# S5 and gated-LRU mixer block with grouped top-2 mixture of experts

A Trainium2 kernel in Tile, and a series of changes to it. Each change is traced through the code, then its result is given.

The kernel runs one block on 256 tokens: an RMS norm, an S5 branch in four chunks, a gated LRU branch in twelve heads, gated projections, a router and 32 experts. Each block of the projection, LRU gate and expert weights is loaded by DMA into `raw`, split by ScalarE and VectorE into a high and a low `F32R` tile (`whi`, `wlo`, four slots each), and multiplied by three TensorE products that accumulate in PSUM. The eight PSUM banks are shared out as four `acc`, two `mid` and two `aux` slots, and VectorE scans carry both recurrences in tiles of pool `mp`. Tokens are gathered by group into 128 slots with indirect DMA, and a second pass runs under `tc.If` when a group has more than 128 tokens. Order comes from the tracked reads and writes of each tile and from the release of slots and pool space; `high_priority` only shifts when ready work is taken.

## The inputs

The reference program's inputs, by name, type and shape:

~~~text
x: float32 [1, 256, 2048]
norm_mix_w: float32 [1, 2048]
w_in: float32 [1, 2048, 7680]
b_gate: float32 [1, 4096]
s5_lam_re: float32 [1, 32, 64]
s5_lam_im: float32 [1, 32, 64]
s5_log_step: float32 [1, 32]
s5_b_re: float32 [1, 32, 64, 16]
s5_b_im: float32 [1, 32, 64, 16]
s5_c_re: float32 [1, 32, 16, 64]
s5_c_im: float32 [1, 32, 16, 64]
s5_d: float32 [1, 512]
s5_w_glu: float32 [1, 512, 512]
s5_b_glu: float32 [1, 512]
lru_conv_w: float32 [1, 4, 1536]
lru_conv_b: float32 [1, 1536]
lru_w_a: float32 [1, 12, 128, 128]
lru_b_a: float32 [1, 1536]
lru_w_x: float32 [1, 12, 128, 128]
lru_b_x: float32 [1, 1536]
lru_lambda: float32 [1, 1536]
w_proj_s5: float32 [1, 512, 2048]
w_proj_lru: float32 [1, 1536, 2048]
w_out: float32 [1, 2048, 2048]
norm_ffn_w: float32 [1, 2048]
w_router_group: float32 [1, 2048, 4]
b_router_group: float32 [1, 4]
w_router_expert: float32 [1, 2048, 32]
b_router_expert: float32 [1, 32]
w_e_gate: float32 [1, 32, 2048, 256]
w_e_up: float32 [1, 32, 2048, 256]
w_e_down: float32 [1, 32, 256, 2048]
norm_final_w: float32 [2048]
~~~

## The kernel

This version passes the check below.

~~~python
import math
from contextlib import ExitStack
import concourse.bass as bass
import concourse.tile as tile
from concourse import mybir
from concourse.masks import make_identity
from concourse._compat import with_exitstack
F32 = mybir.dt.float32
F32R = mybir.dt.float32r
I32 = mybir.dt.int32
AF = mybir.ActivationFunctionType
ALU = mybir.AluOpType
AX = mybir.AxisListType
PSUM = bass.MemoryType.PSUM
DRAM = bass.MemoryType.DRAM
P = 128
T = 256
D = 2048
KD = 16
HEADS = 12
EPS = 1e-6
MAGIC = 12582912.0
LN2_HI = 0.693359375
LN2_LO = -2.12194440e-4
TWO_PI = (6.28125, 0.0019350051879882812, 2.0 * math.pi - 6.28125 - 0.0019350051879882812)
C_NMIX, C_BGATE, C_S5D, C_BGLU, C_CONVW, C_CONVB, C_BA, C_BX, C_LAM, C_NFFN, C_LRE, C_LIM, C_LST, C_END = (
    0, 16, 48, 52, 56, 104, 116, 128, 140, 152, 168, 184, 200, 216)
@with_exitstack
def block_kernel(
    ctx: ExitStack,
    tc: tile.TileContext,
    x: bass.AP,
    prm_d: bass.AP,
    s5bc_d: bass.AP,
    wr_d: bass.AP,
    br_d: bass.AP,
    wfin_d: bass.AP,
    w_in: bass.AP,
    w_ax: bass.AP,
    w_glu: bass.AP,
    w_ps5: bass.AP,
    w_plru: bass.AP,
    w_out: bass.AP,
    w_exp: bass.AP,
    out: bass.AP,
):
    nc = tc.nc
    V, A, G, PE = nc.vector, nc.scalar, nc.gpsimd, nc.tensor
    AHEAD = 4000
    const = ctx.enter_context(tc.tile_pool(name="const", bufs=1))
    units = ctx.enter_context(tc.tile_pool(name="units", bufs=1))
    psum = ctx.enter_context(tc.tile_pool(name="psum", bufs=1, space=PSUM))
    dram = ctx.enter_context(tc.tile_pool(name="dram", bufs=1, space=DRAM))
    x1_d = dram.tile([T, D], F32, name="x1_d")
    uid = [0]
    def nm(s):
        uid[0] += 1
        return f"{s}_{uid[0]}"
    def acc_bank():
        return psum.tile([P, 512], F32, tag="acc", bufs=4, name=nm("acc"))
    def mid_bank():
        return psum.tile([P, 512], F32, tag="mid", bufs=2, name=nm("mid"))
    def aux_bank():
        return psum.tile([P, 512], F32, tag="aux", bufs=2, name=nm("aux"))
    ident = const.tile([P, P], F32, name="ident")
    make_identity(nc, ident)
    prm = const.tile([P, C_END], F32, name="prm")
    mhalf = const.tile([P, 2], F32, name="mhalf")
    V.memset(mhalf, -0.5)
    def col(c, i=0):
        return prm[:, c + i:c + i + 1]
    def split(src, n, pool=units):
        hi = pool.tile([P, 1024], F32R, tag="whi", bufs=4, name=nm("whi"))
        lo = pool.tile([P, 1024], F32R, tag="wlo", bufs=4, name=nm("wlo"))
        with tc.high_priority(AHEAD):
            A.activation(hi[:, :n], src, AF.Copy)
            V.tensor_tensor(lo[:, :n], src, hi[:, :n].bitcast(F32), op=ALU.subtract)
        return hi, lo
    def mm3(ps, whi, wlo, ahi, alo, first, last):
        PE.matmul(ps, whi, ahi, start=first, stop=False)
        PE.matmul(ps, whi, alo, start=False, stop=False)
        PE.matmul(ps, wlo, ahi, start=False, stop=last)
    def mm3w(ps, ahi, alo, whi, wlo, first, last):
        PE.matmul(ps, ahi, whi, start=first, stop=False)
        PE.matmul(ps, alo, whi, start=False, stop=False)
        PE.matmul(ps, ahi, wlo, start=False, stop=last)
    def rsqrt_small(pool, v, n, tag):
        r = pool.tile([P, n], F32, name=nm(tag))
        t = pool.tile([P, n], F32, name=nm(tag))
        G.tensor_tensor(r, v, mhalf[:, :n], op=ALU.pow)
        V.tensor_tensor(t, r, r, op=ALU.mult)
        V.tensor_tensor(t, t, v, op=ALU.mult)
        V.tensor_scalar(t, t, -0.5, 1.5, op0=ALU.mult, op1=ALU.add)
        V.tensor_tensor(r, r, t, op=ALU.mult)
        return r
    left = ExitStack()
    right = ExitStack()
    brp = left.enter_context(tc.tile_pool(name="brp", bufs=1, reuse_waits="tile"))
    mraw = left.enter_context(tc.tile_pool(name="mraw", bufs=1, reuse_waits="tile"))
    hp = right.enter_context(tc.tile_pool(name="hp", bufs=1, side="right", reuse_waits="tile"))
    tb_ = right.enter_context(tc.tile_pool(name="tb_", bufs=1, side="right", reuse_waits="tile"))
    br_hi = brp.tile([P, KD, T], F32R, name="br_hi")
    br_lo = brp.tile([P, KD, T], F32R, name="br_lo")
    hT_hi = hp.tile([P, KD, T], F32R, name="hT_hi")
    hT_lo = hp.tile([P, KD, T], F32R, name="hT_lo")
    part = hp.tile([P, KD, T], F32, name="part")
    def load_unit(src, n):
        raw = mraw.tile([P, 2048], F32, tag="raw", bufs=3, name=nm("raw"))
        with tc.high_priority(AHEAD):
            nc.sync.dma_start(raw[:, :n], src)
        return raw
    with tc.tile_pool(name="xp", bufs=1, side="right", reuse_waits="tile") as xp:
        xt = xp.tile([P, 2, D], F32, name="xt")
        sq = xp.tile([P, D], F32, name="sq")
        for h in range(2):
            nc.sync.dma_start(xt[:, h, :], x[h * P:(h + 1) * P, :])
            if h == 0:
                nc.gpsimd.dma_start(prm, prm_d)
        ss = xp.tile([P, 2], F32, name="ss")
        for h in range(2):
            A.activation(sq, xt[:, h, :], AF.Square, accum_out=ss[:, h:h + 1])
            vv = xp.tile([P, 1], F32, name=nm("vv"))
            V.tensor_scalar(vv, ss[:, h:h + 1], 1.0 / D, EPS, op0=ALU.mult, op1=ALU.add)
            r = rsqrt_small(xp, vv, 1, "rs")
            V.tensor_scalar(xt[:, h, :], xt[:, h, :], r, None, op0=ALU.mult)
        for k2 in range(KD // 2):
            ps = acc_bank()
            for kk in range(2):
                k = 2 * k2 + kk
                for h in range(2):
                    PE.transpose(ps[:, kk * T + h * P: kk * T + (h + 1) * P], xt[:, h, k * P:(k + 1) * P], ident)
                src = ps[:, kk * T:(kk + 1) * T]
                A.activation(hT_hi[:, k, :], src, AF.Copy, scale=col(C_NMIX, k))
                V.scalar_tensor_tensor(hT_lo[:, k, :], src, col(C_NMIX, k), hT_hi[:, k, :].bitcast(F32),
                                       op0=ALU.mult, op1=ALU.subtract)
    wks = ExitStack()
    wk = wks.enter_context(tc.tile_pool(name="wk", bufs=1, side="right", reuse_waits="tile"))
    half_b = tb_.tile([P, C_LAM - C_BGATE], F32, name="half_b")
    V.tensor_scalar(half_b, prm[:, C_BGATE:C_LAM], 0.5, None, op0=ALU.mult)
    def hcol(c, i=0):
        c = c - C_BGATE
        return half_b[:, c + i:c + i + 1]
    def exp_parts(z, n, tag):
        t = lambda s, dt=F32: wk.tile([P, n], dt, name=nm(tag + s))
        zc, kf, r, q = t("zc"), t("kf"), t("r"), t("q")
        V.tensor_scalar(zc, z, 88.0, -87.0, op0=ALU.min, op1=ALU.max)
        V.tensor_scalar(kf, zc, math.log2(math.e), MAGIC, op0=ALU.mult, op1=ALU.add)
        V.tensor_scalar(kf, kf, MAGIC, None, op0=ALU.subtract)
        V.scalar_tensor_tensor(r, kf, -LN2_HI, zc, op0=ALU.mult, op1=ALU.add)
        V.scalar_tensor_tensor(r, kf, -LN2_LO, r, op0=ALU.mult, op1=ALU.add)
        V.tensor_scalar(q, r, 1.0 / math.factorial(8), None, op0=ALU.mult)
        for k in range(7, 0, -1):
            V.scalar_tensor_tensor(q, q, 1.0 / math.factorial(k), r, op0=ALU.add, op1=ALU.mult)
        ei, eo = t("ei", I32), t("eo", I32)
        V.tensor_scalar(ei, kf, 127.0, None, op0=ALU.add)
        V.tensor_scalar(eo, ei, 23, None, op0=ALU.logical_shift_left)
        return eo.bitcast(F32), q
    zin = wk.tile([P, 28], F32, name="zin")
    V.tensor_copy(zin[:, 0:16], prm[:, C_LST:C_LST + 16])
    V.tensor_scalar(zin[:, 16:28], prm[:, C_LAM:C_LAM + 12], -1.0, None, op0=ALU.mult)
    V.tensor_tensor(zin[:, 16:28], zin[:, 16:28], prm[:, C_LAM:C_LAM + 12], op=ALU.min)
    E0, q0 = exp_parts(zin, 28, "e0")
    ex = wk.tile([P, 28], F32, name="ex")
    V.scalar_tensor_tensor(ex, q0, 1.0, E0, op0=ALU.add, op1=ALU.mult)
    step = ex[:, 0:16]
    ey = ex[:, 16:28]
    lw = wk.tile([P, 12], F32, name="lw")
    lw2 = wk.tile([P, 12], F32, name="lw2")
    sp = wk.tile([P, 12], F32, name="sp")
    V.tensor_scalar(lw, ey, 2.0, None, op0=ALU.add)
    V.reciprocal(lw, lw)
    V.tensor_tensor(lw, lw, ey, op=ALU.mult)
    V.tensor_tensor(lw2, lw, lw, op=ALU.mult)
    V.tensor_scalar(sp, lw2, 2.0 / 17, None, op0=ALU.mult)
    for k in (15, 13, 11, 9, 7, 5, 3):
        V.scalar_tensor_tensor(sp, sp, 2.0 / k, lw2, op0=ALU.add, op1=ALU.mult)
    V.scalar_tensor_tensor(sp, sp, 2.0, lw, op0=ALU.add, op1=ALU.mult)
    nl = wk.tile([P, 12], F32, name="nl")
    V.tensor_scalar(nl, prm[:, C_LAM:C_LAM + 12], -1.0, 0.0, op0=ALU.mult, op1=ALU.max)
    V.tensor_tensor(sp, sp, nl, op=ALU.add)
    sp2 = tb_.tile([P, 12], F32, name="sp2")
    sp4n = tb_.tile([P, 12], F32, name="sp4n")
    V.tensor_scalar(sp2, sp, 2.0, None, op0=ALU.mult)
    V.tensor_scalar(sp4n, sp, -4.0, None, op0=ALU.mult)
    t16 = lambda s: wk.tile([P, 16], F32, name=nm(s))
    lre, lim = prm[:, C_LRE:C_LRE + 16], prm[:, C_LIM:C_LIM + 16]
    zr, th = t16("zr"), t16("th")
    V.tensor_tensor(zr, lre, step, op=ALU.mult)
    V.tensor_tensor(th, lim, step, op=ALU.mult)
    E1, q1 = exp_parts(zr, 16, "e1")
    rho, rm1 = tb_.tile([P, 16], F32, name="rho"), t16("rm1")
    V.scalar_tensor_tensor(rho, q1, 1.0, E1, op0=ALU.add, op1=ALU.mult)
    V.tensor_tensor(rm1, q1, E1, op=ALU.mult)
    V.scalar_tensor_tensor(rm1, E1, -1.0, rm1, op0=ALU.add, op1=ALU.add)
    kt, hx, y2, sn, cs = t16("kt"), t16("hx"), t16("y2"), t16("sn"), t16("cs")
    V.tensor_scalar(kt, th, 1.0 / (2 * math.pi), MAGIC, op0=ALU.mult, op1=ALU.add)
    V.tensor_scalar(kt, kt, MAGIC, None, op0=ALU.subtract)
    V.scalar_tensor_tensor(hx, kt, -TWO_PI[0], th, op0=ALU.mult, op1=ALU.add)
    V.scalar_tensor_tensor(hx, kt, -TWO_PI[1], hx, op0=ALU.mult, op1=ALU.add)
    V.scalar_tensor_tensor(hx, kt, -TWO_PI[2], hx, op0=ALU.mult, op1=ALU.add)
    V.tensor_scalar(hx, hx, 0.5, None, op0=ALU.mult)
    V.tensor_tensor(y2, hx, hx, op=ALU.mult)
    V.tensor_scalar(sn, y2, 1.0 / math.factorial(13), None, op0=ALU.mult)
    V.tensor_scalar(cs, y2, 1.0 / math.factorial(12), None, op0=ALU.mult)
    for i, k in enumerate((11, 9, 7, 5, 3)):
        s = -1.0 if i % 2 == 0 else 1.0
        V.scalar_tensor_tensor(sn, sn, s / math.factorial(k), y2, op0=ALU.add, op1=ALU.mult)
        V.scalar_tensor_tensor(cs, cs, s / math.factorial(k - 1), y2, op0=ALU.add, op1=ALU.mult)
    V.scalar_tensor_tensor(sn, sn, 1.0, hx, op0=ALU.add, op1=ALU.mult)
    V.tensor_scalar(cs, cs, 1.0, None, op0=ALU.add)
    omc, nre, nim, den = t16("omc"), t16("nre"), t16("nim"), t16("den")
    cre, cim, ta, tb = t16("cre"), t16("cim"), t16("ta"), t16("tb")
    LOC = 17
    loc_c = tb_.tile([P, 16, LOC], F32, name="loc_c")
    loc_s = tb_.tile([P, 16, LOC], F32, name="loc_s")
    blk_c = tb_.tile([P, 16, LOC], F32, name="blk_c")
    blk_s = tb_.tile([P, 16, LOC], F32, name="blk_s")
    V.tensor_tensor(omc, sn, sn, op=ALU.mult)
    V.tensor_scalar(omc, omc, 2.0, None, op0=ALU.mult)
    V.tensor_scalar(loc_c[:, :, 1], omc, -1.0, 1.0, op0=ALU.mult, op1=ALU.add)
    V.scalar_tensor_tensor(loc_s[:, :, 1], sn, 2.0, cs, op0=ALU.mult, op1=ALU.mult)
    V.tensor_tensor(nre, rho, omc, op=ALU.mult)
    V.tensor_tensor(nre, rm1, nre, op=ALU.subtract)
    V.tensor_tensor(nim, rho, loc_s[:, :, 1], op=ALU.mult)
    V.tensor_tensor(den, lre, lre, op=ALU.mult)
    V.tensor_tensor(ta, lim, lim, op=ALU.mult)
    V.tensor_tensor(den, den, ta, op=ALU.add)
    V.reciprocal(den, den)
    V.tensor_tensor(ta, nre, lre, op=ALU.mult)
    V.tensor_tensor(tb, nim, lim, op=ALU.mult)
    V.tensor_tensor(ta, ta, tb, op=ALU.add)
    V.tensor_tensor(cre, ta, den, op=ALU.mult)
    V.tensor_tensor(ta, nim, lre, op=ALU.mult)
    V.tensor_tensor(tb, nre, lim, op=ALU.mult)
    V.tensor_tensor(ta, ta, tb, op=ALU.subtract)
    V.tensor_tensor(cim, ta, den, op=ALU.mult)
    bt = tb_.tile([P, 4, 2, P], F32, name="bt")
    cp = tb_.tile([P, 16, 2, 32], F32, name="cp")
    if True:
        s5bc = wk.tile([P, 4, 16, 16], F32, name="s5bc")
        nc.gpsimd.dma_start(s5bc, s5bc_d)
        bpad = wk.tile([P, 2, 16, 32], F32, name="bpad")
        G.memset(bpad, 0.0)
        G.memset(cp, 0.0)
        b1 = wk.tile([P, 16, 16], F32, name="b1")
        b2 = wk.tile([P, 16, 16], F32, name="b2")
        creb = cre[:, :, None].to_broadcast([P, 16, 16])
        cimb = cim[:, :, None].to_broadcast([P, 16, 16])
        for ri in range(2):
            V.tensor_tensor(b1, s5bc[:, ri], creb, op=ALU.mult)
            V.tensor_tensor(b2, s5bc[:, 1 - ri], cimb, op=ALU.mult)
            for j in range(2):
                pr = slice(64 * j, 64 * j + 64)
                V.tensor_tensor(bpad[pr, ri, :, 16 * j:16 * j + 16], b1[pr], b2[pr],
                                op=ALU.subtract if ri == 0 else ALU.add)
                V.tensor_scalar(cp[pr, :, ri, 16 * j:16 * j + 16], s5bc[pr, 2 + ri],
                                1.0 if ri == 0 else -1.0, None, op0=ALU.mult)
        for c in range(4):
            ps = aux_bank()
            for ri in range(2):
                PE.transpose(ps[:, ri * P:(ri + 1) * P],
                             bpad[:, ri, 4 * c:4 * c + 4, :].rearrange("p s i -> p (s i)"), ident)
            A.activation(bt[:, c], ps[:, :2 * P].rearrange("p (r n) -> p r n", r=2), AF.Copy)
    pt1 = wk.tile([P, 16, 8], F32, name="pt1")
    pt2 = wk.tile([P, 16, 8], F32, name="pt2")
    def powers(tc_, ts_):
        V.memset(tc_[:, :, 0], 1.0)
        V.memset(ts_[:, :, 0], 0.0)
        n = 1
        while n < 16:
            bc = tc_[:, :, n:n + 1].to_broadcast([P, 16, n])
            bs = ts_[:, :, n:n + 1].to_broadcast([P, 16, n])
            ac, as_ = tc_[:, :, 1:n + 1], ts_[:, :, 1:n + 1]
            oc, os_ = tc_[:, :, n + 1:2 * n + 1], ts_[:, :, n + 1:2 * n + 1]
            p1, p2 = pt1[:, :, :n], pt2[:, :, :n]
            V.tensor_tensor(p1, ac, bc, op=ALU.mult)
            V.tensor_tensor(p2, as_, bs, op=ALU.mult)
            V.tensor_tensor(oc, p1, p2, op=ALU.subtract)
            V.tensor_tensor(p1, ac, bs, op=ALU.mult)
            V.tensor_tensor(p2, as_, bc, op=ALU.mult)
            V.tensor_tensor(os_, p1, p2, op=ALU.add)
            n *= 2
    powers(loc_c, loc_s)
    V.tensor_copy(blk_c[:, :, 1], loc_c[:, :, 16])
    V.tensor_copy(blk_s[:, :, 1], loc_s[:, :, 16])
    powers(blk_c, blk_s)
    rho16 = t16("rho16")
    V.tensor_tensor(rho16, rho, rho, op=ALU.mult)
    for _ in range(3):
        V.tensor_tensor(rho16, rho16, rho16, op=ALU.mult)
    d_loc = tb_.tile([P, 16, 16], F32, name="d_loc")
    d_blk = tb_.tile([P, 16, 16], F32, name="d_blk")
    V.tensor_copy(d_loc, rho[:, :, None].to_broadcast([P, 16, 16]))
    V.tensor_copy(d_blk, rho16[:, :, None].to_broadcast([P, 16, 16]))
    V.memset(d_loc[:, :, 0], 0.0)
    V.memset(d_blk[:, :, 0], 0.0)
    wks.close()
    mps = ExitStack()
    mp = mps.enter_context(tc.tile_pool(name="mp", bufs=1, side="right", reuse_waits="tile"))
    def in_unit(u):
        raw = load_unit(w_in[u], 2048)
        ps = acc_bank()[:, :T]
        for hf in range(2):
            hi, lo = split(raw[:, hf * 1024:(hf + 1) * 1024], 1024)
            for kk in range(8):
                k = hf * 8 + kk
                cs_ = slice(kk * P, (kk + 1) * P)
                mm3(ps, hi[:, cs_], lo[:, cs_], hT_hi[:, k, :], hT_lo[:, k, :], k == 0, k == KD - 1)
        return ps
    uT = tb_.tile([P, 4, T], F32, name="uT")
    def s5_chunk(c):
        yps[c] = aux_bank()
        SB = 2
        for sb in range(4 // SB):
            bz = mp.tile([P, 2, SB, T], F32, tag="bz", bufs=2, name=nm("bz"))
            gz = mp.tile([P, 2, SB, T], F32, tag="gz", bufs=2, name=nm("gz"))
            s0 = 4 * c + sb * SB
            for i in range(SB):
                s = s0 + i
                q = s % 4
                rows = slice(32 * q, 32 * q + 32)
                ps = mid_bank()
                for ri in range(2):
                    PE.matmul(ps[:, ri * T:(ri + 1) * T], bt[rows, c, ri, :], uT[rows, c, :], start=True, stop=True,
                              tile_position=(32 * q, 0))
                p3 = ps.rearrange("p (r j t) -> p r j t", r=2, t=16)
                lc = loc_c[:, s, None, 0:16].to_broadcast([P, 16, 16])
                ls = loc_s[:, s, None, 0:16].to_broadcast([P, 16, 16])
                tt = mp.tile([P, 2, T], F32, tag="st", bufs=3, name=nm("st"))
                ttv = tt.rearrange("p r (j t) -> p r j t", t=16)
                bzv = bz[:, :, i, :].rearrange("p r (j t) -> p r j t", t=16)
                V.tensor_tensor(ttv[:, 0], p3[:, 1], ls, op=ALU.mult)
                V.tensor_tensor(ttv[:, 1], p3[:, 0], ls, op=ALU.mult)
                V.tensor_tensor(bzv[:, 0], p3[:, 0], lc, op=ALU.mult)
                V.tensor_tensor(bzv[:, 1], p3[:, 1], lc, op=ALU.mult)
                V.tensor_tensor(bz[:, 0, i, :], bz[:, 0, i, :], tt[:, 0], op=ALU.add)
                V.tensor_tensor(bz[:, 1, i, :], bz[:, 1, i, :], tt[:, 1], op=ALU.subtract)
            d3 = mp.tile([P, SB * T], F32, tag="d3", bufs=2, name=nm("d3"))
            A.activation(d3.rearrange("p (s j t) -> p s j t", s=SB, t=16),
                         d_loc[:, s0:s0 + SB, None, :].to_broadcast([P, SB, 16, 16]), AF.Copy)
            bz4 = bz.rearrange("p r s (j t) -> p r s j t", t=16)
            gz4 = gz.rearrange("p r s (j t) -> p r s j t", t=16)
            def scan():
                for ri in range(2):
                    V.tensor_tensor_scan(gz[:, ri].rearrange("p s t -> p (s t)"), d3,
                                         bz[:, ri].rearrange("p s t -> p (s t)"), 0.0, op0=ALU.mult, op1=ALU.add)
            scan()
            w = lambda: mp.tile([P, SB, 16], F32, tag="cw", bufs=8, name=nm("cw"))
            bc, bs = blk_c[:, s0:s0 + SB, 0:16], blk_s[:, s0:s0 + SB, 0:16]
            gr, gi = gz4[:, 0, :, :, 15], gz4[:, 1, :, :, 15]
            t1, t2, yr, yi, vr, vi = w(), w(), w(), w(), w(), w()
            V.tensor_tensor(yr, gr, bc, op=ALU.mult)
            V.tensor_tensor(t1, gi, bs, op=ALU.mult)
            V.tensor_tensor(yi, gi, bc, op=ALU.mult)
            V.tensor_tensor(t2, gr, bs, op=ALU.mult)
            V.tensor_tensor(yr, yr, t1, op=ALU.add)
            V.tensor_tensor(yi, yi, t2, op=ALU.subtract)
            fl = lambda t: t.rearrange("p s j -> p (s j)")
            db = fl(d_blk[:, s0:s0 + SB, :])
            V.tensor_tensor_scan(fl(vr), db, fl(yr), 0.0, op0=ALU.mult, op1=ALU.add)
            V.tensor_tensor_scan(fl(vi), db, fl(yi), 0.0, op0=ALU.mult, op1=ALU.add)
            bc, bs = blk_c[:, s0:s0 + SB, 1:16], blk_s[:, s0:s0 + SB, 1:16]
            v_r, v_i = vr[:, :, 0:15], vi[:, :, 0:15]
            t1, t2, yr, yi = w(), w(), w(), w()
            t1, t2, yr, yi = t1[:, :, 0:15], t2[:, :, 0:15], yr[:, :, 0:15], yi[:, :, 0:15]
            V.tensor_tensor(yr, v_r, bc, op=ALU.mult)
            V.tensor_tensor(t1, v_i, bs, op=ALU.mult)
            V.tensor_tensor(yi, v_i, bc, op=ALU.mult)
            V.tensor_tensor(t2, v_r, bs, op=ALU.mult)
            V.tensor_tensor(yr, yr, t1, op=ALU.subtract)
            V.tensor_tensor(yi, yi, t2, op=ALU.add)
            rb = rho[:, s0:s0 + SB, None].to_broadcast([P, SB, 15])
            V.tensor_tensor(yr, yr, rb, op=ALU.mult)
            V.tensor_tensor(yi, yi, rb, op=ALU.mult)
            V.tensor_tensor(bz4[:, 0, :, 1:16, 0], bz4[:, 0, :, 1:16, 0], yr, op=ALU.add)
            V.tensor_tensor(bz4[:, 1, :, 1:16, 0], bz4[:, 1, :, 1:16, 0], yi, op=ALU.add)
            scan()
            lc = loc_c[:, s0:s0 + SB, None, 0:16].to_broadcast([P, SB, 16, 16])
            ls = loc_s[:, s0:s0 + SB, None, 0:16].to_broadcast([P, SB, 16, 16])
            tr = mp.tile([P, SB, T], F32, tag="st", bufs=3, name=nm("so"))
            ti = mp.tile([P, SB, T], F32, tag="st", bufs=3, name=nm("so"))
            V.tensor_tensor(tr.rearrange("p s (j t) -> p s j t", t=16), gz4[:, 1], ls, op=ALU.mult)
            V.tensor_tensor(ti.rearrange("p s (j t) -> p s j t", t=16), gz4[:, 0], ls, op=ALU.mult)
            V.tensor_tensor(bz4[:, 0], gz4[:, 0], lc, op=ALU.mult)
            V.tensor_tensor(bz4[:, 1], gz4[:, 1], lc, op=ALU.mult)
            V.tensor_tensor(bz[:, 0], bz[:, 0], tr, op=ALU.subtract)
            V.tensor_tensor(bz[:, 1], bz[:, 1], ti, op=ALU.add)
            for i in range(SB):
                s = s0 + i
                q = s % 4
                for ri in range(2):
                    PE.matmul(yps[c][32 * q:32 * q + 32, :T], cp[:, s, ri, :], bz[:, ri, i, :],
                              start=(ri == 0), stop=(ri == 1), tile_position=(0, 32 * q))
        V.scalar_tensor_tensor(uT[:, c, :], uT[:, c, :], col(C_S5D, c), yps[c][:, :T], op0=ALU.mult, op1=ALU.add)
    yps = {}
    for c in range(4):
        ps = in_unit(c)
        with tc.high_priority(AHEAD):
            A.activation(uT[:, c, :], ps, AF.Copy)
    s5_chunk(0)
    for h in range(HEADS):
        ps = in_unit(16 + h)
        with tc.high_priority(AHEAD):
            A.activation(part[:, 4 + h, :], ps, AF.Gelu_apprx_tanh)
    s5_chunk(1)
    def lru_head(h, ps_in, whi, wlo, off):
        lt = lambda tag, n=T, dt=F32, bufs=1: mp.tile([P, n], dt, tag=tag, bufs=bufs, name=nm(tag))
        xc = lt("xc", bufs=3)
        with tc.high_priority(AHEAD):
            A.activation(xc, ps_in, AF.Identity, bias=col(C_CONVB, h), scale=col(C_CONVW, 36 + h))
            for k in range(3):
                n = T - 3 + k
                V.scalar_tensor_tensor(xc[:, 3 - k:], ps_in[:, :n], col(C_CONVW, 12 * k + h), xc[:, 3 - k:],
                                       op0=ALU.mult, op1=ALU.add)
        xh, xl = lt("xh", dt=F32R), lt("xl", dt=F32R)
        A.activation(xh, xc, AF.Copy)
        V.tensor_tensor(xl, xc, xh.bitcast(F32), op=ALU.subtract)
        ps = mid_bank()
        for w in range(2):
            cs_ = slice(off + w * P, off + (w + 1) * P)
            mm3(ps[:, w * T:(w + 1) * T], whi[:, cs_], wlo[:, cs_], xh, xl, True, True)
        tr, ti = lt("tr", bufs=3), lt("ti", bufs=3)
        A.activation(tr, ps[:, :T], AF.Tanh, bias=hcol(C_BA, h), scale=0.5)
        A.activation(ti, ps[:, T:], AF.Tanh, bias=hcol(C_BX, h), scale=0.5)
        p_, a_ = lt("p", bufs=3), lt("a", bufs=3)
        A.activation(p_, tr, AF.Tanh, bias=sp2[:, h:h + 1], scale=sp2[:, h:h + 1])
        A.activation(a_, tr, AF.Exp, bias=sp4n[:, h:h + 1], scale=sp4n[:, h:h + 1])
        return ti, tr, p_, a_, xc
    def lru_tail(h, ti, tr, p_, a_, xc):
        lt = lambda tag, n=T, dt=F32, bufs=1: mp.tile([P, n], dt, tag=tag, bufs=bufs, name=nm(tag))
        t_ = lt("t")
        V.scalar_tensor_tensor(t_, a_, 1.0, p_, op0=ALU.add, op1=ALU.mult)
        V.scalar_tensor_tensor(t_, t_, -2.0, p_, op0=ALU.add, op1=ALU.mult)
        A.activation(p_, p_, AF.Sqrt, scale=0.25)
        A.activation(a_, t_, AF.Copy, bias=1.0)
        V.scalar_tensor_tensor(p_, t_, 2.0, p_, op0=ALU.add, op1=ALU.mult)
        V.memset(p_[:, 0:1], 0.5)
        V.scalar_tensor_tensor(ti, ti, 1.0, xc, op0=ALU.add, op1=ALU.mult)
        V.tensor_tensor(ti, ti, p_, op=ALU.mult)
        V.tensor_tensor_scan(tr, a_, ti, 0.0, op0=ALU.mult, op1=ALU.add)
        V.tensor_tensor(tr, tr, part[:, 4 + h, :], op=ALU.mult)
        A.activation(br_hi[:, 4 + h, :], tr, AF.Copy)
        V.tensor_tensor(br_lo[:, 4 + h, :], tr, br_hi[:, 4 + h, :].bitcast(F32), op=ALU.subtract)
    def gate_lru(d):
        ps = in_unit(44 + d)
        with tc.high_priority(AHEAD):
            A.activation(part[:, d, :], ps, AF.Tanh, bias=hcol(C_BGATE, 16 + d), scale=0.5)
    for h4 in range(3):
        wax = None
        for i2 in range(2):
            st = []
            for i in (2 * i2, 2 * i2 + 1):
                ps = in_unit(4 + 4 * h4 + i)
                if wax is None:
                    raw = load_unit(w_ax[h4], 1024)
                    wax = split(raw[:, :1024], 1024)
                st.append(lru_head(4 * h4 + i, ps, *wax, 256 * i))
            for i in range(2):
                lru_tail(4 * h4 + 2 * i2 + i, *st[i])
                gate_lru(4 * h4 + 2 * i2 + i)
    s5_chunk(2)
    for d in range(HEADS, KD):
        gate_lru(d)
    s5_chunk(3)
    for d in range(KD):
        raw = load_unit(w_plru[d], 1536)
        ps = acc_bank()[:, :T]
        for hf in range(2):
            hi, lo = split(raw[:, hf * 768:(hf + 1) * 768], 768)
            for kk in range(6):
                k = hf * 6 + kk
                cs_ = slice(kk * P, (kk + 1) * P)
                mm3(ps, hi[:, cs_], lo[:, cs_], br_hi[:, 4 + k, :], br_lo[:, 4 + k, :], k == 0, k == HEADS - 1)
        V.scalar_tensor_tensor(part[:, d, :], part[:, d, :], 1.0, ps, op0=ALU.add, op1=ALU.mult)
    y_hi = mp.tile([P, 4, T], F32R, tag="bz", bufs=2, name="y_hi")
    y_lo = mp.tile([P, 4, T], F32R, tag="gz", bufs=2, name="y_lo")
    A.activation(uT, uT, AF.Gelu_apprx_tanh)
    A.activation(y_hi, uT, AF.Copy)
    V.tensor_tensor(y_lo, uT, y_hi.bitcast(F32), op=ALU.subtract)
    raw = load_unit(w_glu, 2048)
    for hf in range(2):
        hi, lo = split(raw[:, hf * 1024:(hf + 1) * 1024], 1024)
        for oo in range(2):
            o = 2 * hf + oo
            ps = acc_bank()[:, :T]
            for k in range(4):
                cs_ = slice((oo * 4 + k) * P, (oo * 4 + k + 1) * P)
                mm3(ps, hi[:, cs_], lo[:, cs_], y_hi[:, k, :], y_lo[:, k, :], k == 0, k == 3)
            tg = hp.tile([P, T], F32, tag="tg", bufs=2, name=nm("tg"))
            A.activation(tg, ps, AF.Tanh, bias=hcol(C_BGLU, o), scale=0.5)
            V.scalar_tensor_tensor(tg, tg, 1.0, uT[:, o, :], op0=ALU.add, op1=ALU.mult)
            A.activation(br_hi[:, o, :], tg, AF.Copy, scale=0.5)
            V.scalar_tensor_tensor(br_lo[:, o, :], tg, 0.5, br_hi[:, o, :].bitcast(F32), op0=ALU.mult, op1=ALU.subtract)
    mps.close()
    mxp = left.enter_context(tc.tile_pool(name="mxp", bufs=1, reuse_waits="tile"))
    mx_hi = mxp.tile([P, 4, T], F32R, name="mx_hi")
    mx_lo = mxp.tile([P, 4, T], F32R, name="mx_lo")
    def mg(d):
        if d < HEADS:
            return br_hi[:, 4 + d, :], br_lo[:, 4 + d, :]
        return mx_hi[:, d - HEADS, :], mx_lo[:, d - HEADS, :]
    for d4 in range(4):
        raw = load_unit(w_ps5[d4], 2048)
        for hf in range(2):
            hi, lo = split(raw[:, hf * 1024:(hf + 1) * 1024], 1024)
            for dd in range(2):
                d = 4 * d4 + 2 * hf + dd
                ps = acc_bank()[:, :T]
                for k in range(4):
                    cs_ = slice((dd * 4 + k) * P, (dd * 4 + k + 1) * P)
                    mm3(ps, hi[:, cs_], lo[:, cs_], br_hi[:, k, :], br_lo[:, k, :], k == 0, k == 3)
                pg = in_unit(28 + d)
                tg = hp.tile([P, T], F32, tag="tg", bufs=2, name=nm("tg"))
                A.activation(tg, pg, AF.Tanh, bias=hcol(C_BGATE, d), scale=0.5)
                V.scalar_tensor_tensor(tg, tg, 1.0, ps, op0=ALU.add, op1=ALU.mult)
                V.tensor_tensor(tg, tg, part[:, d, :], op=ALU.add)
                mh, ml = mg(d)
                A.activation(mh, tg, AF.Copy, scale=0.5)
                V.scalar_tensor_tensor(ml, tg, 0.5, mh.bitcast(F32), op0=ALU.mult, op1=ALU.subtract)
    right.close()
    eraw = ctx.enter_context(tc.tile_pool(name="eraw", bufs=1, side="right", reuse_waits="tile"))
    rp = ExitStack()
    rt = rp.enter_context(tc.tile_pool(name="rt", bufs=1, side="right", reuse_waits="tile"))
    EB = 4
    def load_exp(e, part_):
        raw = eraw.tile([P, 4096], F32, tag="eraw", bufs=EB, name=nm("eraw"))
        with tc.high_priority(AHEAD):
            nc.sync.dma_start(raw, w_exp[e][:, part_ * 4096:(part_ + 1) * 4096])
        return raw
    x1 = rt.tile([P, 2, D], F32, name="x1")
    for h in range(2):
        nc.sync.dma_start(x1[:, h, :], x[h * P:(h + 1) * P, :])
    wr = rt.tile([P, KD, 36], F32, name="wr")
    nc.sync.dma_start(wr, wr_d)
    V.tensor_tensor(wr, wr, prm[:, C_NFFN:C_NFFN + KD, None].to_broadcast([P, KD, 36]), op=ALU.mult)
    rbias = rt.tile([P, 36], F32, name="rbias")
    nc.sync.dma_start(rbias, br_d.to_broadcast([P, 36]))
    ss1 = rt.tile([P, 2, 4], F32, name="ss1")
    lgT = mid_bank()
    for nb in range(4):
        ps = [acc_bank() for _ in range(2)]
        for kg in range(4):
            raw = load_unit(w_out[nb, kg], 2048)
            for hf in range(2):
                hi, lo = split(raw[:, hf * 1024:(hf + 1) * 1024], 1024)
                for kk in range(2):
                    k = 4 * kg + 2 * hf + kk
                    cs_ = slice(kk * 512, (kk + 1) * 512)
                    mh, ml = mg(k)
                    for h in range(2):
                        ts_ = slice(h * P, (h + 1) * P)
                        mm3w(ps[h], mh[:, ts_], ml[:, ts_], hi[:, cs_], lo[:, cs_], k == 0, k == KD - 1)
        ns = slice(nb * 512, (nb + 1) * 512)
        xT = rt.tile([P, 4, T], F32, tag="xT", bufs=2, name=nm("xT"))
        for h in range(2):
            V.tensor_tensor(x1[:, h, ns], ps[h], x1[:, h, ns], op=ALU.add)
            sqt = rt.tile([P, 512], F32, tag="sqt", bufs=2, name=nm("sqt"))
            A.activation(sqt, x1[:, h, ns], AF.Square, accum_out=ss1[:, h, nb:nb + 1])
            nc.sync.dma_start(x1_d[h * P:(h + 1) * P, ns], x1[:, h, ns])
            pt = aux_bank()
            for kk in range(4):
                PE.transpose(pt[:, kk * P:(kk + 1) * P], x1[:, h, nb * 512 + kk * P: nb * 512 + (kk + 1) * P], ident)
            V.tensor_copy(xT[:, :, h * P:(h + 1) * P], pt.rearrange("p (k t) -> p k t", k=4))
        for kk in range(4):
            k = 4 * nb + kk
            PE.matmul(lgT[:36, :T], wr[:, k, :], xT[:, kk, :], start=(k == 0), stop=(k == KD - 1))
    left.close()
    mo = ctx.enter_context(tc.tile_pool(name="mo", bufs=1, reuse_waits="tile"))
    wfin = mo.tile([P, D], F32, name="wfin")
    nc.gpsimd.dma_start(wfin, wfin_d.to_broadcast([P, D]))
    iota4 = mo.tile([P, 4], F32, name="iota4")
    G.iota(iota4, [[1, 4]], base=-64, channel_multiplier=0, allow_small_or_imprecise_dtypes=True)
    iota8 = mo.tile([P, 8], F32, name="iota8")
    G.iota(iota8, [[1, 8]], base=-64, channel_multiplier=0, allow_small_or_imprecise_dtypes=True)
    iotag = mo.tile([P, 4, P], F32, name="iotag")
    G.iota(iotag, [[256, 4], [1, P]], base=-64 * 256, channel_multiplier=0, allow_small_or_imprecise_dtypes=True)
    ones = mo.tile([P, P], F32, name="ones")
    V.memset(ones, 1.0)
    tri = mo.tile([P, P], F32, name="tri")
    G.affine_select(tri, ones, pattern=[[1, P]], compare_op=ALU.is_gt, fill=0.0, base=0, channel_multiplier=-1)
    val = mo.tile([P, 2, 10], F32, name="val")
    for h in range(2):
        G.iota(val[:, h, 0:1], [[1, 1]], base=1 + h * P, channel_multiplier=1, allow_small_or_imprecise_dtypes=True)
    ssum = mo.tile([P, 2], F32, name="ssum")
    V.tensor_reduce(ssum, ss1, axis=AX.X, op=ALU.add)
    V.tensor_scalar(ssum, ssum, 1.0 / D, EPS, op0=ALU.mult, op1=ALU.add)
    rstd = rsqrt_small(mo, ssum, 2, "rr")
    V.tensor_copy(val[:, :, 1], rstd)
    lgs = mo.tile([36, T], F32, name="lgs")
    A.activation(lgs, lgT[:36, :T], AF.Copy)
    lps = aux_bank()
    lg = mo.tile([P, 2, 36], F32, name="lg")
    for h in range(2):
        PE.transpose(lps[:, h * 36:(h + 1) * 36], lgs[:, h * P:(h + 1) * P], ident[:36, :36])
    for h in range(2):
        V.scalar_tensor_tensor(lg[:, h, :], lps[:, h * 36:(h + 1) * 36], rstd[:, h:h + 1], rbias,
                               op0=ALU.mult, op1=ALU.add)
    def bc(ap2, n):
        return ap2[:, :, None].to_broadcast([P, 2, n])
    def first_max(src, n, iota, tag):
        m = mo.tile([P, 2], F32, name=nm(tag + "m"))
        V.tensor_reduce(m, src, axis=AX.X, op=ALU.max)
        eq = mo.tile([P, 2, n], F32, name=nm(tag + "e"))
        V.tensor_tensor(eq, src, bc(m, n), op=ALU.is_equal)
        io = iota[:, None, :].to_broadcast([P, 2, n])
        V.scalar_tensor_tensor(eq, eq, -64.0, io, op0=ALU.mult, op1=ALU.add)
        ix = mo.tile([P, 2], F32, name=nm(tag + "i"))
        V.tensor_reduce(ix, eq, axis=AX.X, op=ALU.min)
        V.tensor_scalar(ix, ix, 64.0, None, op0=ALU.add)
        oh = mo.tile([P, 2, n], F32, name=nm(tag + "o"))
        V.tensor_tensor(oh, io, bc(ix, n), op=ALU.is_equal)
        return m, ix, oh
    gl = lg[:, :, 0:4]
    gmax, gidx, goh = first_max(gl, 4, iota4, "g")
    pps = aux_bank()
    PE.matmul(pps[:, 0:4], tri, goh[:, 0, :], start=True, stop=True)
    PE.matmul(pps[:, 4:8], tri, goh[:, 1, :], start=True, stop=False)
    PE.matmul(pps[:, 4:8], ones, goh[:, 0, :], start=False, stop=True)
    PE.matmul(pps[:, 8:12], ones, goh[:, 0, :], start=True, stop=False)
    PE.matmul(pps[:, 8:12], ones, goh[:, 1, :], start=False, stop=True)
    ge = mo.tile([P, 2, 4], F32, name="ge")
    V.tensor_tensor(ge, gl, bc(gmax, 4), op=ALU.subtract)
    A.activation(ge, ge, AF.Exp)
    gtop = mo.tile([P, 2], F32, name="gtop")
    V.tensor_reduce(gtop, ge, axis=AX.X, op=ALU.add)
    V.reciprocal(gtop, gtop)
    es4 = mo.tile([P, 2, 4, 8], F32, name="es4")
    V.tensor_tensor(es4, lg[:, :, 4:36].rearrange("p h (g e) -> p h g e", g=4),
                    goh[:, :, :, None].to_broadcast([P, 2, 4, 8]), op=ALU.mult)
    es = mo.tile([P, 2, 8], F32, name="es")
    V.tensor_reduce(es, es4.rearrange("p h g e -> p h e g"), axis=AX.X, op=ALU.add)
    m1, _, oh1 = first_max(es, 8, iota8, "x")
    V.scalar_tensor_tensor(es, oh1, -1e30, es, op0=ALU.mult, op1=ALU.add)
    m2, _, oh2 = first_max(es, 8, iota8, "y")
    dd = mo.tile([P, 2], F32, name="dd")
    V.tensor_tensor(dd, m2, m1, op=ALU.subtract)
    A.activation(dd, dd, AF.Exp)
    w1 = mo.tile([P, 2], F32, name="w1")
    V.tensor_scalar(w1, dd, 1.0, None, op0=ALU.add)
    V.reciprocal(w1, w1)
    V.tensor_tensor(w1, w1, gtop, op=ALU.mult)
    V.tensor_tensor(dd, dd, w1, op=ALU.mult)
    V.tensor_tensor(oh1, oh1, bc(w1, 8), op=ALU.mult)
    V.tensor_tensor(oh2, oh2, bc(dd, 8), op=ALU.mult)
    V.tensor_tensor(val[:, :, 2:10], oh1, oh2, op=ALU.add)
    posw = mo.tile([P, 2, 4], F32, name="posw")
    V.tensor_tensor(posw, goh, pps[:, 0:8].rearrange("p (h g) -> p h g", h=2), op=ALU.mult)
    key = mo.tile([P, 2], F32, name="key")
    V.tensor_reduce(key, posw, axis=AX.X, op=ALU.add)
    V.scalar_tensor_tensor(key, gidx, 256.0, key, op0=ALU.mult, op1=ALU.add)
    cnt = mo.tile([P, 1], F32, name="cnt")
    V.tensor_reduce(cnt, pps[:, 8:12], axis=AX.X, op=ALU.max)
    cnti = mo.tile([P, 1], I32, name="cnti")
    V.tensor_copy(cnti, cnt)
    rp.close()
    def moe_pass(q):
        sel = mo.tile([P, 2, 512], F32, tag="sel", bufs=1, name=nm("sel"))
        for h in range(2):
            V.tensor_scalar(sel[:, h, :], iotag.rearrange("p g s -> p (g s)"), 128.0 * q, key[:, h:h + 1],
                            op0=ALU.add, op1=ALU.is_equal)
        sps = aux_bank()
        for g in range(4):
            for h in range(2):
                PE.matmul(sps[:, g * 10:(g + 1) * 10], sel[:, h, g * P:(g + 1) * P], val[:, h, :],
                          start=(h == 0), stop=(h == 1))
        sl = mo.tile([P, 4, 10], F32, tag="sl", name=nm("sl"))
        V.tensor_copy(sl, sps[:, :40].rearrange("p (g c) -> p g c", g=4))
        gi = mo.tile([P, 4], I32, tag="gi", name=nm("gi"))
        si = mo.tile([P, 4], I32, tag="si", name=nm("si"))
        tm = mo.tile([P, 4], F32, tag="tm", name=nm("tm"))
        V.tensor_scalar(gi, sl[:, :, 0], -1.0, 0.0, op0=ALU.add, op1=ALU.max)
        V.tensor_scalar(tm, sl[:, :, 0], 0.0, 4096.0, op0=ALU.is_equal, op1=ALU.mult)
        V.scalar_tensor_tensor(si, sl[:, :, 0], -1.0, tm, op0=ALU.add, op1=ALU.add)
        rc = mo.tile([P, 4, 8], F32, tag="rc", name=nm("rc"))
        V.tensor_tensor(rc, sl[:, :, 2:10], sl[:, :, 1:2].to_broadcast([P, 4, 8]), op=ALU.mult)
        xg, xgh, xgl = {}, {}, {}
        def gather(g):
            xg[g] = mo.tile([P, D], F32, tag="xg", bufs=2, name=nm("xg"))
            G.indirect_dma_start(out=xg[g], out_offset=None, in_=x1_d,
                                 in_offset=bass.IndirectOffsetOnAxis(ap=gi[:, g:g + 1], axis=0))
        def turn(g):
            xgh[g] = mo.tile([P, KD, P], F32R, tag="xgh", bufs=2, name=nm("xgh"))
            xgl[g] = mo.tile([P, KD, P], F32R, tag="xgl", bufs=2, name=nm("xgl"))
            for k4 in range(4):
                pt = aux_bank()
                for kk in range(4):
                    k = 4 * k4 + kk
                    PE.transpose(pt[:, kk * P:(kk + 1) * P], xg[g][:, k * P:(k + 1) * P], ident)
                wv = prm[:, C_NFFN + 4 * k4:C_NFFN + 4 * k4 + 4, None].to_broadcast([P, 4, P])
                xw = mo.tile([P, 4, P], F32, tag="xw", bufs=2, name=nm("xw"))
                V.tensor_tensor(xw, pt.rearrange("p (k s) -> p k s", k=4), wv, op=ALU.mult)
                ks = slice(4 * k4, 4 * k4 + 4)
                A.activation(xgh[g][:, ks, :], xw, AF.Copy)
                V.tensor_tensor(xgl[g][:, ks, :], xw, xgh[g][:, ks, :].bitcast(F32), op=ALU.subtract)
        acts = {}
        def gate_up(e, mid=None):
            g = e // 8
            ps = mid_bank()
            for pt_ in range(2):
                raw = load_exp(e, pt_)
                for qq in range(4):
                    hi, lo = split(raw[:, qq * 1024:(qq + 1) * 1024], 1024)
                    for kk in range(2):
                        k = 8 * pt_ + 2 * qq + kk
                        cs_ = slice(kk * 512, (kk + 1) * 512)
                        mm3w(ps, xgh[g][:, k, :], xgl[g][:, k, :], hi[:, cs_], lo[:, cs_], k == 0, k == KD - 1)
                if pt_ == 0 and mid is not None:
                    mid()
            sg = mo.tile([P, 256], F32, tag="sg", bufs=2, name=nm("sg"))
            A.activation(sg, ps[:, 0:256], AF.Silu, scale=sl[:, g, 1:2])
            ac = mo.tile([P, 256], F32, tag="ac", bufs=2, name=nm("ac"))
            V.scalar_tensor_tensor(ac, ps[:, 256:512], rc[:, g, e % 8:e % 8 + 1], sg, op0=ALU.mult, op1=ALU.mult)
            acts[e] = ac
        aT = {}
        def turn_act(e):
            pt = aux_bank()
            for f in range(2):
                PE.transpose(pt[:, f * P:(f + 1) * P], acts[e][:, f * P:(f + 1) * P], ident)
            ah = mo.tile([P, 256], F32R, tag="ah", bufs=2, name=nm("ah"))
            al = mo.tile([P, 256], F32R, tag="al", bufs=2, name=nm("al"))
            A.activation(ah, pt[:, :256], AF.Copy)
            V.tensor_tensor(al, pt[:, :256], ah.bitcast(F32), op=ALU.subtract)
            aT[e] = (ah, al)
        og = {}
        def down(e):
            g, j = e // 8, e % 8
            if j == 0:
                og[g] = [acc_bank() for _ in range(4)]
            ah, al = aT[e]
            raw = load_exp(e, 2)
            for qq in range(4):
                f, n2 = qq // 2, qq % 2
                hi, lo = split(raw[:, qq * 1024:(qq + 1) * 1024], 1024)
                fs = slice(f * P, (f + 1) * P)
                for nn in range(2):
                    cs_ = slice(nn * 512, (nn + 1) * 512)
                    mm3w(og[g][2 * n2 + nn], ah[:, fs], al[:, fs], hi[:, cs_], lo[:, cs_],
                         j == 0 and f == 0, j == 7 and f == 1)
        def finish(g):
            st = mo.tile([P, 4], F32, tag="st4", bufs=2, name=nm("st4"))
            for nb in range(4):
                ns = slice(nb * 512, (nb + 1) * 512)
                V.tensor_tensor(xg[g][:, ns], og[g][nb], xg[g][:, ns], op=ALU.add)
                A.activation(og[g][nb], xg[g][:, ns], AF.Square, accum_out=st[:, nb:nb + 1])
            s1 = mo.tile([P, 1], F32, tag="s1", bufs=2, name=nm("s1"))
            V.tensor_reduce(s1, st, axis=AX.X, op=ALU.add)
            V.tensor_scalar(s1, s1, 1.0 / D, EPS, op0=ALU.mult, op1=ALU.add)
            r = rsqrt_small(mo, s1, 1, "rf")
            V.scalar_tensor_tensor(xg[g], xg[g], r, wfin, op0=ALU.mult, op1=ALU.mult)
            G.indirect_dma_start(out=out, out_offset=bass.IndirectOffsetOnAxis(ap=si[:, g:g + 1], axis=0),
                                 in_=xg[g], in_offset=None, bounds_check=T - 1, oob_is_err=False)
        gather(0)
        turn(0)
        for e in range(33):
            if e < 32:
                if e % 8 == 4 and e < 24:
                    gather(e // 8 + 1)
                gate_up(e, (lambda: turn_act(e - 1)) if e else None)
                if e % 8 == 6 and e < 24:
                    turn(e // 8 + 1)
            else:
                turn_act(e - 1)
            if e:
                down(e - 1)
                if e % 8 == 0:
                    finish(e // 8 - 1)
    moe_pass(0)
    big = nc.values_load(cnti[0:1, 0:1], min_val=0, max_val=T)
    with tc.If(big > P):
        moe_pass(1)
def _layout(i):
    import numpy as np
    c = np.ascontiguousarray
    def cols(a):
        return np.asarray(a).reshape(-1, P).T
    def st(a):
        return np.asarray(a).reshape(16, 2, 64).transpose(1, 2, 0).reshape(P, 16)
    a = {k: np.asarray(v) for k, v in i.items()}
    prm = np.concatenate([
        cols(a["norm_mix_w"][0]), cols(a["b_gate"][0]), cols(a["s5_d"][0]), cols(a["s5_b_glu"][0]),
        cols(a["lru_conv_w"][0]), cols(a["lru_conv_b"][0]), cols(a["lru_b_a"][0]), cols(a["lru_b_x"][0]),
        cols(a["lru_lambda"][0]), cols(a["norm_ffn_w"][0]),
        st(a["s5_lam_re"][0]), st(a["s5_lam_im"][0]),
        st(np.broadcast_to(a["s5_log_step"][0][:, None], (32, 64))),
    ], axis=1)
    bre, bim = (a[n][0].reshape(16, 2, 64, 16).transpose(1, 2, 0, 3).reshape(P, 256) for n in ("s5_b_re", "s5_b_im"))
    cre, cim = (a[n][0].reshape(16, 2, 16, 64).transpose(1, 3, 0, 2).reshape(P, 256) for n in ("s5_c_re", "s5_c_im"))
    s5bc = np.concatenate([bre, bim, cre, cim], axis=1).reshape(P, 4, 16, 16)
    wr = np.concatenate([a["w_router_group"][0], a["w_router_expert"][0]], axis=1)
    wr = wr.reshape(KD, P, 36).transpose(1, 0, 2)
    br = np.concatenate([a["b_router_group"][0], a["b_router_expert"][0]])[None, :]
    w_in = a["w_in"][0].reshape(KD, P, 60, P).transpose(2, 1, 0, 3).reshape(60, P, 2048)
    w_ax = np.stack([a["lru_w_a"][0], a["lru_w_x"][0]], axis=1)
    w_ax = w_ax.reshape(3, 4, 2, P, P).transpose(0, 3, 1, 2, 4).reshape(3, P, 1024)
    w_glu = a["s5_w_glu"][0].reshape(4, P, 4, P).transpose(1, 2, 0, 3).reshape(P, 2048)
    w_ps5 = a["w_proj_s5"][0].reshape(4, P, 4, 4, P).transpose(2, 1, 3, 0, 4).reshape(4, P, 2048)
    w_plru = a["w_proj_lru"][0].reshape(HEADS, P, KD, P).transpose(2, 1, 0, 3).reshape(KD, P, 1536)
    w_out = a["w_out"][0].reshape(4, 4, P, 4, 512).transpose(3, 0, 2, 1, 4).reshape(4, 4, P, 2048)
    gu = np.concatenate([a["w_e_gate"][0], a["w_e_up"][0]], axis=2)
    gu = gu.reshape(32, KD, P, 512).transpose(0, 2, 1, 3).reshape(32, P, KD * 512)
    dn = a["w_e_down"][0].reshape(32, 2, P, D).transpose(0, 2, 1, 3).reshape(32, P, 2 * D)
    w_exp = np.concatenate([gu, dn], axis=2)
    arrays = [a["x"][0], prm, s5bc, wr, br, a["norm_final_w"][None, :], w_in, w_ax, w_glu, w_ps5, w_plru, w_out, w_exp]
    return [c(v) for v in arrays]
_NAMES = ["x", "prm", "s5bc", "wr", "br", "wfin", "w_in", "w_ax", "w_glu", "w_ps5", "w_plru", "w_out", "w_exp"]
def build(nc, laid):
    args = [nc.dram_tensor(f"in_{n}_dram", v.shape, mybir.dt.from_np(v.dtype), kind="ExternalInput").ap()
            for n, v in zip(_NAMES, laid)]
    args.append(nc.dram_tensor("out_0_dram", (T, D), F32, kind="ExternalOutput").ap())
    with tile.TileContext(nc, schedule_with_timeline_sim=True) as tc:
        block_kernel(tc, *args)
def kernel(**inputs):
    import concourse.bacc as _bacc
    from concourse.bass_utils import run_bass_kernel_spmd as _run
    nc = _bacc.Bacc("TRN2", target_bir_lowering=False, num_devices=1)
    laid = _layout(inputs)
    build(nc, laid)
    r = _run(nc, [{f"in_{n}_dram": v for n, v in zip(_NAMES, laid)}], core_ids=[0])
    return r.results[0]["out_0_dram"].reshape(1, T, D)
~~~

## The check

Each version is built for the chip and then run in the instruction-level simulator with its race detector on. The run must end, and the outputs must be finite and agree with the reference within bounds. A version can fail by a data race (a PSUM bank conflict among them), a semaphore race, a deadlock, NaN or inf, wrong values, a read of memory that it has not written, or a refusal by the build. The simulator fills memory that was never written with NaN and refuses most reads of bytes that still belong to an earlier tile. Tile gives a tile its slot at its first write; tiles of one tag take their slots in the order in which the code first writes them, while other ready work may be reordered; a deadlock over slots is found when the kernel is built.

## Change 1, to the kernel above

~~~diff
--- before.py
+++ after.py
@@ -46,7 +46,7 @@
 ):
     nc = tc.nc
     V, A, G, PE = nc.vector, nc.scalar, nc.gpsimd, nc.tensor
-    AHEAD = 4000
+    AHEAD = 600
     const = ctx.enter_context(tc.tile_pool(name="const", bufs=1))
     units = ctx.enter_context(tc.tile_pool(name="units", bufs=1))
     psum = ctx.enter_context(tc.tile_pool(name="psum", bufs=1, space=PSUM))
@@ -309,7 +309,6 @@
         return ps
     uT = tb_.tile([P, 4, T], F32, name="uT")
     def s5_chunk(c):
-        yps[c] = aux_bank()
         SB = 2
         for sb in range(4 // SB):
             bz = mp.tile([P, 2, SB, T], F32, tag="bz", bufs=2, name=nm("bz"))
@@ -395,23 +394,22 @@
     yps = {}
     for c in range(4):
         ps = in_unit(c)
-        with tc.high_priority(AHEAD):
-            A.activation(uT[:, c, :], ps, AF.Copy)
-    s5_chunk(0)
+        A.activation(uT[:, c, :], ps, AF.Copy)
     for h in range(HEADS):
         ps = in_unit(16 + h)
-        with tc.high_priority(AHEAD):
-            A.activation(part[:, 4 + h, :], ps, AF.Gelu_apprx_tanh)
-    s5_chunk(1)
+        A.activation(part[:, 4 + h, :], ps, AF.Gelu_apprx_tanh)
+    for c in range(4):
+        yps[c] = aux_bank()
+        s5_chunk(c)
     def lru_head(h, ps_in, whi, wlo, off):
         lt = lambda tag, n=T, dt=F32, bufs=1: mp.tile([P, n], dt, tag=tag, bufs=bufs, name=nm(tag))
-        xc = lt("xc", bufs=3)
-        with tc.high_priority(AHEAD):
-            A.activation(xc, ps_in, AF.Identity, bias=col(C_CONVB, h), scale=col(C_CONVW, 36 + h))
-            for k in range(3):
-                n = T - 3 + k
-                V.scalar_tensor_tensor(xc[:, 3 - k:], ps_in[:, :n], col(C_CONVW, 12 * k + h), xc[:, 3 - k:],
-                                       op0=ALU.mult, op1=ALU.add)
+        xpad = lt("xpad", T + 3, bufs=2)
+        V.memset(xpad[:, 0:3], 0.0)
+        A.activation(xpad[:, 3:], ps_in, AF.Copy)
+        xc = lt("xc", bufs=2)
+        A.activation(xc, xpad[:, 0:T], AF.Identity, bias=col(C_CONVB, h), scale=col(C_CONVW, h))
+        for k in range(1, 4):
+            V.scalar_tensor_tensor(xc, xpad[:, k:k + T], col(C_CONVW, 12 * k + h), xc, op0=ALU.mult, op1=ALU.add)
         xh, xl = lt("xh", dt=F32R), lt("xl", dt=F32R)
         A.activation(xh, xc, AF.Copy)
         V.tensor_tensor(xl, xc, xh.bitcast(F32), op=ALU.subtract)
@@ -419,15 +417,12 @@
         for w in range(2):
             cs_ = slice(off + w * P, off + (w + 1) * P)
             mm3(ps[:, w * T:(w + 1) * T], whi[:, cs_], wlo[:, cs_], xh, xl, True, True)
-        tr, ti = lt("tr", bufs=3), lt("ti", bufs=3)
+        tr, ti = lt("tr", bufs=2), lt("ti", bufs=2)
         A.activation(tr, ps[:, :T], AF.Tanh, bias=hcol(C_BA, h), scale=0.5)
         A.activation(ti, ps[:, T:], AF.Tanh, bias=hcol(C_BX, h), scale=0.5)
-        p_, a_ = lt("p", bufs=3), lt("a", bufs=3)
+        p_, a_ = lt("p", bufs=2), lt("a", bufs=2)
         A.activation(p_, tr, AF.Tanh, bias=sp2[:, h:h + 1], scale=sp2[:, h:h + 1])
         A.activation(a_, tr, AF.Exp, bias=sp4n[:, h:h + 1], scale=sp4n[:, h:h + 1])
-        return ti, tr, p_, a_, xc
-    def lru_tail(h, ti, tr, p_, a_, xc):
-        lt = lambda tag, n=T, dt=F32, bufs=1: mp.tile([P, n], dt, tag=tag, bufs=bufs, name=nm(tag))
         t_ = lt("t")
         V.scalar_tensor_tensor(t_, a_, 1.0, p_, op0=ALU.add, op1=ALU.mult)
         V.scalar_tensor_tensor(t_, t_, -2.0, p_, op0=ALU.add, op1=ALU.mult)
@@ -441,27 +436,17 @@
         V.tensor_tensor(tr, tr, part[:, 4 + h, :], op=ALU.mult)
         A.activation(br_hi[:, 4 + h, :], tr, AF.Copy)
         V.tensor_tensor(br_lo[:, 4 + h, :], tr, br_hi[:, 4 + h, :].bitcast(F32), op=ALU.subtract)
-    def gate_lru(d):
+    for h4 in range(3):
+        pss = [in_unit(4 + 4 * h4 + i) for i in range(1)]
+        raw = load_unit(w_ax[h4], 1024)
+        whi, wlo = split(raw[:, :1024], 1024)
+        for i in range(4):
+            if i:
+                pss.append(in_unit(4 + 4 * h4 + i))
+            lru_head(4 * h4 + i, pss[i], whi, wlo, 256 * i)
+    for d in range(KD):
         ps = in_unit(44 + d)
-        with tc.high_priority(AHEAD):
-            A.activation(part[:, d, :], ps, AF.Tanh, bias=hcol(C_BGATE, 16 + d), scale=0.5)
-    for h4 in range(3):
-        wax = None
-        for i2 in range(2):
-            st = []
-            for i in (2 * i2, 2 * i2 + 1):
-                ps = in_unit(4 + 4 * h4 + i)
-                if wax is None:
-                    raw = load_unit(w_ax[h4], 1024)
-                    wax = split(raw[:, :1024], 1024)
-                st.append(lru_head(4 * h4 + i, ps, *wax, 256 * i))
-            for i in range(2):
-                lru_tail(4 * h4 + 2 * i2 + i, *st[i])
-                gate_lru(4 * h4 + 2 * i2 + i)
-    s5_chunk(2)
-    for d in range(HEADS, KD):
-        gate_lru(d)
-    s5_chunk(3)
+        A.activation(part[:, d, :], ps, AF.Tanh, bias=hcol(C_BGATE, 16 + d), scale=0.5)
     for d in range(KD):
         raw = load_unit(w_plru[d], 1536)
         ps = acc_bank()[:, :T]
@@ -807,7 +792,7 @@
     args = [nc.dram_tensor(f"in_{n}_dram", v.shape, mybir.dt.from_np(v.dtype), kind="ExternalInput").ap()
             for n, v in zip(_NAMES, laid)]
     args.append(nc.dram_tensor("out_0_dram", (T, D), F32, kind="ExternalOutput").ap())
-    with tile.TileContext(nc, schedule_with_timeline_sim=True) as tc:
+    with tile.TileContext(nc) as tc:
         block_kernel(tc, *args)
 def kernel(**inputs):
     import concourse.bacc as _bacc
~~~

The change regroups the S5 chunks, LRU heads and gate units, convolves from a padded `xpad`, lowers `AHEAD` and buffer counts, and drops the scheduler option. Two things are to be checked: whether the `w_ax` tiles `whi` and `wlo` can stay held across four `lru_head` calls while `in_unit` still gets slots, and whether each `xpad` offset meets its own `C_CONVW` tap.

`whi` and `wlo` have 4 slots each. The `w_ax` split takes one of each and is read until the `mm3` of head i=3. `in_unit` splits two halves, and the 24 products of a half are traced before the next split, so when a split asks in the head loop, only the `w_ax` tile still has later readers: 1 of 4. Slots of one tag go out in code order, so holders are always earlier tiles and the oldest unfinished instruction finds a slot. A head's `acc` bank is emptied by one line, `A.activation(xpad[:, 3:], ps_in, AF.Copy)`. The 2 `xpad` slots come free through earlier heads, whose `w_ax` tiles are already written.

`xpad[:, 0:3]` is zero and column 3 holds input 0, so `xpad[:, k:k + T]` at t is input t-3+k. The `Identity` pairs offset 0 with `col(C_CONVW, h)`, tap 0; the loop pairs k = 1, 2, 3 with `12 * k + h`. The removed lines gave tap 3 the undelayed input and tap k a delay of 3-k, the same pairing. Offset 3 ends at T+3, the tile's width.

Verdict: it passes the check.

Result: the version passed the check.

## Change 2, on top of change 1

~~~diff
--- before.py
+++ after.py
@@ -135,7 +135,7 @@
                                        op0=ALU.mult, op1=ALU.subtract)
     wks = ExitStack()
     wk = wks.enter_context(tc.tile_pool(name="wk", bufs=1, side="right", reuse_waits="tile"))
-    half_b = tb_.tile([P, C_LAM - C_BGATE], F32, name="half_b")
+    half_b = wk.tile([P, C_LAM - C_BGATE], F32, name="half_b")
     V.tensor_scalar(half_b, prm[:, C_BGATE:C_LAM], 0.5, None, op0=ALU.mult)
     def hcol(c, i=0):
         c = c - C_BGATE
@@ -309,6 +309,7 @@
         return ps
     uT = tb_.tile([P, 4, T], F32, name="uT")
     def s5_chunk(c):
+        yps[c] = aux_bank()
         SB = 2
         for sb in range(4 // SB):
             bz = mp.tile([P, 2, SB, T], F32, tag="bz", bufs=2, name=nm("bz"))
~~~

The change allocates `half_b` from `wk` instead of `tb_` and adds a second `yps[c] = aux_bank()` at the top of `s5_chunk`. Two things are to be checked: whether the caller's replaced `aux_bank()` tile, never written, holds none of the two `aux` slots, and whether `half_b` still owns its bytes at every `hcol` read traced after `wks.close()`.

The caller runs `yps[c] = aux_bank()`, and `s5_chunk` rebinds `yps[c]` before any matmul. A tile gets its slot at its first write, and the caller's tile has none, so it takes 0 of the 2 `aux` slots. The inner tile takes one at its first `cp` matmul and is freed by the last line of the chunk. This place holds.

`half_b` now lives in `wk`, while `hcol` is read in `lru_head`, the gate loop, the `w_glu` loop and the `w_ps5` loop, after `wks.close()`. Its release depends on all these readers, so it keeps its bytes and every read is valid. `mp`, opened over the space of `wk` with `reuse_waits="tile"`, must wait for that release. In `s5_chunk(0)` two `mid` banks are written; their VectorE readers write `st` and `bz` of `mp`, which wait; the third `mid_bank()` meets 2 of 2 slots held. `xpad` waits as well, so heads 0 to 3 keep 4 of 4 `acc` banks.

`half_b` waits for the `hcol(C_BGLU, o)` Tanh, which needs `y_hi`, `uT`, `yps[0]` and finally `bz`. Nothing can move.

Verdict: it deadlocks.

Result: the version deadlocked.

~~~text
DeadlockException: Deadlock detected!
Tile mid_167_1479 (needed by I-1480, InstMatmult from kernel.py::324) is waiting for a slot of tag 'mid' of pool 'psum' (bufs=2); all of that tag's slots are held by mid_148_1411, mid_150_1421.
Tile acc_372_2367 (needed by I-2372, InstMatmult from kernel.py::80) is waiting for a slot of tag 'acc' of pool 'psum' (bufs=4); all of that tag's slots are held by acc_305_1965, acc_324_2070, acc_340_2169, acc_356_2268.
Tile whi_392_2473 (needed by I-2475, InstActivation from kernel.py::76) is waiting for a slot of tag 'whi' of pool 'units' (bufs=4); all of that tag's slots are held by whi_311_2024, whi_373_2368, whi_375_2396, whi_378_2426.
[cut]
~~~

## Change 3, to the kernel above

~~~diff
--- before.py
+++ after.py
@@ -741,7 +741,8 @@
             for nb in range(4):
                 ns = slice(nb * 512, (nb + 1) * 512)
                 V.tensor_tensor(xg[g][:, ns], og[g][nb], xg[g][:, ns], op=ALU.add)
-                A.activation(og[g][nb], xg[g][:, ns], AF.Square, accum_out=st[:, nb:nb + 1])
+                sqt = mo.tile([P, 512], F32, tag="sqf", bufs=1, name=nm("sqf"))
+                A.activation(sqt, xg[g][:, ns], AF.Square, accum_out=st[:, nb:nb + 1])
             s1 = mo.tile([P, 1], F32, tag="s1", bufs=2, name=nm("s1"))
             V.tensor_reduce(s1, st, axis=AX.X, op=ALU.add)
             V.tensor_scalar(s1, s1, 1.0 / D, EPS, op0=ALU.mult, op1=ALU.add)
~~~

The change sends the elementwise output of the `Square` in `finish` to a new one-buffer SBUF tile `sqf` instead of back into `og[g][nb]`. Two things are to be checked: whether `mo` with the added `sqf` slot fits in SBUF beside every pool open with it, and whether the four `sqt` tiles can take turns in that slot while `st` keeps each sum.

`mo` opens before `rp.close()`, so `const`, `units`, `eraw` and `rt` are open beside it. Per partition, with tiles padded to 32 bytes, they take 1,408, 32,768, 65,536 and 31,168 bytes, 130,880 in all. The Trainium skill's page on SBUF leaves 224 - 16 = 208 KiB usable, 212,992 bytes, so `mo` has no more than 82,112.

In `mo`, the pairs of `xg`, `xgh` and `xgl` take 49,152 bytes; `wfin` 8,192; `sg`, `ac`, `ah` and `al` 8,192; `sel` and `xw` 8,192; `iotag` 2,048; `lgs`, `ones` and `tri` 2,048. The small tiles add 2,656, of which 512 are the sixteen separately named tiles of `rsqrt_small` in `finish`. That is 80,480 bytes, which fits. `sqf` adds 512 × 4 = 2,048 and brings it to 82,528, at least 416 bytes above the room.

The turns in the slot are sound: `sqt` is written by each `Square` and read by nobody, and `accum_out=st[:, nb:nb + 1]` puts each sum in its own column. The pool cannot be placed, so the build stops.

Verdict: the build refuses it.

Result: the version was refused by the build.

~~~text
ValueError: Not enough space for pool "mo" with 80.59375 kb per partition, max_allocated=0 in MemoryType.SB. There was 80.03125 kb per partition left
  Pool allocated at kernel.py:568
  line 818, in kernel: build(nc, laid)
  line 812, in build: block_kernel(tc, *args)
~~~

## Change 4, on top of change 1

~~~diff
--- before.py
+++ after.py
@@ -46,7 +46,7 @@
 ):
     nc = tc.nc
     V, A, G, PE = nc.vector, nc.scalar, nc.gpsimd, nc.tensor
-    AHEAD = 600
+    AHEAD = 4000
     const = ctx.enter_context(tc.tile_pool(name="const", bufs=1))
     units = ctx.enter_context(tc.tile_pool(name="units", bufs=1))
     psum = ctx.enter_context(tc.tile_pool(name="psum", bufs=1, space=PSUM))
@@ -309,6 +309,7 @@
         return ps
     uT = tb_.tile([P, 4, T], F32, name="uT")
     def s5_chunk(c):
+        yps[c] = aux_bank()
         SB = 2
         for sb in range(4 // SB):
             bz = mp.tile([P, 2, SB, T], F32, tag="bz", bufs=2, name=nm("bz"))
@@ -792,7 +793,7 @@
     args = [nc.dram_tensor(f"in_{n}_dram", v.shape, mybir.dt.from_np(v.dtype), kind="ExternalInput").ap()
             for n, v in zip(_NAMES, laid)]
     args.append(nc.dram_tensor("out_0_dram", (T, D), F32, kind="ExternalOutput").ap())
-    with tile.TileContext(nc) as tc:
+    with tile.TileContext(nc, schedule_with_timeline_sim=True) as tc:
         block_kernel(tc, *args)
 def kernel(**inputs):
     import concourse.bacc as _bacc
~~~

The change raises `AHEAD` to 4000, turns on `schedule_with_timeline_sim`, and adds a second `yps[c] = aux_bank()` inside `s5_chunk`. Two things are to be checked: whether no early `split` waits for a `whi` or `wlo` slot whose release depends on an `acc` evacuation queued behind it, and whether the caller's unwritten `aux_bank()` tile holds none of the two `aux` slots.

An `in_unit` takes two of the 4 `whi` and `wlo` slots in turn, freed by its own `mm3` products into one of 4 `acc` banks. A lead of 4000 lets later splits run early, but slots of one tag still go out in code order, so every holder is an earlier tile. In code order the mixer never has more than two `acc` banks awaiting readers, `ps` and `pg` of the `w_ps5` loop, nor more than two `whi` tiles, that loop's `hi` and one half of `in_unit(28 + d)`. In the head loop it is the `w_ax` tile and one half. In the expert loop it is one `whi` tile and the four banks of `og[g]`, which `finish` is done with before `down` writes the next four. The oldest unfinished matmul therefore gets its weights and its bank, and its evacuation follows. A split without a free slot is not ready work, so it is not placed on ScalarE ahead of that evacuation.

The caller's `yps[c] = aux_bank()` is rebound on the first line of `s5_chunk`. Slots are given at first write, so that tile holds 0 of 2. The inner tile is written by the `cp` matmuls and read by the closing `V.scalar_tensor_tensor(uT[:, c, :], ...)`: one live bank per chunk.

Verdict: it passes the check.

Result: the version passed the check.
